# A change to a kernel

A Trainium2 kernel in raw Bass. Each change is traced through the code before it is run; then its result is given, and at the end why.

## The inputs

From the reference program:

~~~python
D_MODEL = 1024
BATCH = 1
SEQ = 1024
DEPTH = 2
POOL_WINDOWS = (2, 4, 8, 16)
N_POOL_GROUPS = 4
POOL_GROUP = D_MODEL // N_POOL_GROUPS
HEAD_DIM = 64
N_HEADS = D_MODEL // HEAD_DIM
N_KV_HEADS = 4
GROUP_SIZE = N_HEADS // N_KV_HEADS
N_BRANCH = 3
CMP_LEN = 32
CMP_STRIDE = 16
CMP_HIDDEN = 4 * HEAD_DIM
SLC_LEN = 64
N_SEL = 4
WINDOW = 256
Q_BLOCK = 128
FORCED_SCORE = 1.0e4
N_BUCKETS = 32
MAX_DISTANCE = 128
D_FF = (7 * D_MODEL) // 2
N_EXPERTS = 8
TOP_K = 2
EPS = 1e-6
NEG = -1e30
TINY = 1e-30
kernel_name = "yoco_pool_nsa_moe_hybrid"
_drawn_inputs = setup_inputs
def setup_inputs(seed: int = 0) -> dict:
    key = jax.random.key(seed)
    ks = iter(jax.random.split(key, 32))
    f32 = jnp.float32
    def nrm(shape, fan_in):
        return jax.random.normal(next(ks), shape, f32) * (fan_in ** -0.5)
    def gain(shape):
        return 1.0 + 0.05 * jax.random.normal(next(ks), shape, f32)
    n_a = DEPTH // 2
    n_b = DEPTH - n_a
    n_dense = (DEPTH + 1) // 2
    n_moe = DEPTH // 2
    HD = N_HEADS * HEAD_DIM
    return {
        "x": jax.random.normal(next(ks), (BATCH, SEQ, D_MODEL), f32),
        "rel_bias": 0.5 * jax.random.normal(next(ks), (N_BUCKETS, N_HEADS), f32),
        "norm_mix": gain((DEPTH, D_MODEL)),
        "norm_ffn": gain((DEPTH, D_MODEL)),
        "pool_w": nrm((n_a, N_POOL_GROUPS, POOL_GROUP, POOL_GROUP), POOL_GROUP),
        "pool_scale": gain((n_a, D_MODEL)),
        "norm_kv": gain((D_MODEL,)),
        "w_kv": nrm((D_MODEL, 2 * N_BRANCH * N_KV_HEADS * HEAD_DIM), D_MODEL),
        "g_k": gain((N_BRANCH, HEAD_DIM)),
        "cmp_pos": 0.1 * jax.random.normal(next(ks), (2, CMP_LEN, HEAD_DIM), f32),
        "cmp_w1": nrm((2, CMP_LEN * HEAD_DIM, CMP_HIDDEN), CMP_LEN * HEAD_DIM),
        "cmp_w2": nrm((2, CMP_HIDDEN, HEAD_DIM), CMP_HIDDEN),
        "w_qg": nrm((n_b, D_MODEL, HD + N_BRANCH * N_HEADS), D_MODEL),
        "g_q": gain((n_b, HEAD_DIM)),
        "w_o": nrm((n_b, HD, D_MODEL), HD),
        "ffn_wg": nrm((n_dense, D_MODEL, D_FF), D_MODEL),
        "ffn_wu": nrm((n_dense, D_MODEL, D_FF), D_MODEL),
        "ffn_wd": nrm((n_dense, D_FF, D_MODEL), D_FF),
        "router": nrm((n_moe, D_MODEL, N_EXPERTS), D_MODEL),
        "moe_wg": nrm((n_moe, N_EXPERTS, D_MODEL, D_FF), D_MODEL),
        "moe_wu": nrm((n_moe, N_EXPERTS, D_MODEL, D_FF), D_MODEL),
        "moe_wd": nrm((n_moe, N_EXPERTS, D_FF, D_MODEL), D_FF),
    }
def setup_inputs(seed=0):
    import zlib
    import numpy as np
    out = dict(_drawn_inputs(seed))
    spreads = {}
    factors = {'norm_kv': 2.702, 'g_k': 4.384, 'g_q': 4.023}
    for name, (base, spread) in spreads.items():
        noise = np.random.default_rng([zlib.crc32(name.encode()), seed]).standard_normal(out[name].shape)
        drawn = base * np.exp(spread * noise) if base else spread * noise
        out[name] = __import__('jax').numpy.asarray(drawn.astype(out[name].dtype))
    for name, factor in factors.items():
        out[name] = (out[name] * factor).astype(out[name].dtype)
    return out
~~~

## The kernel

This version passes the check below. Parts that the changes do not touch are left out, as marked.

~~~python
import concourse.bass as bass
from concourse import mybir
from contextlib import ExitStack, contextmanager
F32, F32R, I32, U32 = mybir.dt.float32, mybir.dt.float32r, mybir.dt.int32, mybir.dt.uint32
ALU, ACT, AX = mybir.AluOpType, mybir.ActivationFunctionType, mybir.AxisListType
SEQ, TILES, EPS = 1024, 8, 1e-6
N_GRP, GRP = 4, 256
N_EXP = 8
N_HEADS, N_KV, DH = 16, 4, 64
N_BUCKETS = 32
NEG, LOWEST = -1e30, -3.0e38
NEAR, CB = 384, 120
VEC = NEAR + 16 * 128
MAX_JOBS, JOB_COUNT_AT, WIDTH_ENDS_AT, WIDTH_COUNTS_AT = 13, 56, 56, 62
JOB_WIDTHS, LONGEST, RECORD_WORDS = (128, 224, 256, 320, 352, 384), 3, 68
# ... lines 16 to 21 left out
def phase_semaphores(nc):
    taken = []
    def new(name):
        taken.append(nc.alloc_semaphore(name))
# ... lines 26 to 29 left out
P = 128
D = 1024
KT = D // P
FF = 3584
MT = FF // P
GROUP = 2
# ... lines 36 to 38 left out
SEGMENTS = 7
def swiglu_jobs(nc, name, wgu, wd, jobs, n_jobs, gather, put, stores, last_base, ident, widths, row_weights):
    CAP = -(-max(widths) // P)
    with ExitStack() as ctx:
        new_semaphore = ctx.enter_context(phase_semaphores(nc))
        def sb(n, shape, dt=F32):
            return ctx.enter_context(nc.sbuf_tensor(f"{name}_{n}", shape, dt))
        def sem(n):
            return new_semaphore(f"{name}_{n}")
        stage, gu_raw = sb("stage", [P, CAP, D]), [sb(f"gu_raw{r}", [P, 2 * D]) for r in range(4)]
        s_gu_loaded = [sem(f"gu_loaded{r}") for r in range(4)]
# ... lines 50 to 55 left out
        wd_raw = [sb(f"wd_raw{s}", [P, GROUP, D]) for s in range(2)]
# ... lines 57 to 59 left out
        hid = [sb(f"hid{s}", [P, CAP * P]) for s in range(2)]
# ... lines 61 to 67 left out
        s_wd_loaded = [sem(f"wd_loaded{s}") for s in range(2)]
# ... lines 69 to 97 left out
        def each_width(eng, body):
            for c in reversed(range(len(widths))):
# ... lines 100 to 102 left out
                with eng.Else():
                    end = eng.value_load(jobs[0:1, WIDTH_ENDS_AT + c:WIDTH_ENDS_AT + c + 1], min_val=0, max_val=MAX_JOBS)
                    first = 0
                    if c + 1 < len(widths):
                        first = eng.value_load(jobs[0:1, WIDTH_ENDS_AT + c + 1:WIDTH_ENDS_AT + c + 2], min_val=0, max_val=MAX_JOBS)
# ... lines 108 to 111 left out
        def _(sp):
# ... lines 113 to 119 left out
            def load_down(ws, j, q, b):
                sp.wait_ge(s_wd_lo, j * NG + q + 1)
                src = wd[bass.ds((ws * NG + q) * GROUP * P, GROUP * P), :]
                sp.dma_start(wd_raw[b][:, :, :], src.rearrange("(a p) d -> p a d", p=P)).then_inc(s_wd_loaded[b], 16)
            first = source(0)
# ... lines 125 to 173 left out
        def _(act):
# ... lines 175 to 186 left out
            def one_job(j, W):
                def job(W):
# ... lines 189 to 215 left out
                    def turned(m, q, s, b):
# ... lines 217 to 237 left out
        def _(dve):
# ... lines 239 to 255 left out
            def one_job(j, W):
                def job(W):
                    tiles = -(-W // P)
                    unit = 12 // tiles
                    def product(N, s):
                        dve.wait_ge(s_silu, N + 1)
                        dve.wait_ge(s_gu, N + 3)
                        dve.tensor_tensor(hid[s][:, 0:W], act_gate[s][:, 0:W],
                                          gate_ps[s][:, W:2 * W] if W == P else up_ps[s][:, 0:W], ALU.mult).then_inc(s_hid, 1)
# ... lines 265 to 316 left out
        def _(pe):
# ... lines 318 to 328 left out
            def one_job(j, W):
                def job(W):
                    tiles = -(-W // P)
                    unit = 12 // tiles
                    def gate_up(n, s):
                        N = j * MT + n
# ... lines 335 to 358 left out
                    def turn_hidden(n, s):
                        N = j * MT + n
# ... lines 361 to 407 left out
        self.eng, self.sem, self.base, self.n = eng, sem, base, 0
# ... lines 409 to 412 left out
def row_rstd(pool, chain, rstd, sums, width, minus_half):
    chain.step(pool.tensor_scalar(rstd, sums, 1.0 / width, EPS, ALU.mult, ALU.add))
# ... lines 415 to 421 left out
    tile(TILES - 2, 0)
    tile(TILES - 1, 1)
def begun(i, n):
# ... lines 425 to 431 stand in the diff
        new_semaphore = ctx.enter_context(phase_semaphores(nc))
        def sb(n, shape, dt=F32):
            return ctx.enter_context(nc.sbuf_tensor(f"pool_{n}", shape, dt))
        def sem(n):
            return new_semaphore(f"pool_{n}")
# ... lines 437 to 448 left out
        d_ps = [ctx.enter_context(nc.psum_tensor(f"pool_d{s}", [P, KT, P], F32)) for s in range(2)]
        y_ps = [ctx.enter_context(nc.psum_tensor(f"pool_y{s}", [P, D], F32)) for s in range(2)]
        s_x = [sem(f"x{i}") for i in range(TILES)]
        s_band, s_g_mix, s_w, s_g_scale, s_g_ffn = (sem(n) for n in ("band", "g_mix", "w", "g_scale", "g_ffn"))
# ... lines 453 to 459 stand in the diff
        spans = [(a, min(a + 512, VEC)) for a in range(0, VEC, 512)]
        vec_ps = [d_ps[n // 2][:, 4 * (n % 2):4 * (n % 2) + 4, :].rearrange("p c n -> p (c n)") for n in range(4)] + [y_ps[0][:, 0:512]]
        def rows(dram, i):
            return dram[i * P:(i + 1) * P, :]
        @block.sync
        def _(sp):
            sp.dma_start(xt[0][:, :], rows(x, 0)).then_inc(s_x[0], 16)
            sp.dma_start(g_mix[:, :], broadcast_rows(gain_mix, D)).then_inc(s_g_mix, 16)
            sp.dma_start(band[:, :, :, :], bands).then_inc(s_band, 16)
            sp.dma_start(xt[1][:, :], rows(x, 1)).then_inc(s_x[1], 16)
            sp.dma_start(w[:, :, :, :], pool_w.rearrange("g (k p) d -> p g k d", p=P)).then_inc(s_w, 16)
            sp.dma_start(xt[2][:, :], rows(x, 2)).then_inc(s_x[2], 16)
            sp.dma_start(g_scale[:, :], broadcast_rows(pool_scale, D)).then_inc(s_g_scale, 16)
            sp.dma_start(g_ffn[:, :], broadcast_rows(gain_ffn, D)).then_inc(s_g_ffn, 16)
# ... lines 474 to 540 left out
        def _(dve):
# ... lines 542 to 547 left out
                dve.scalar_tensor_tensor(out=xh[i % 4][:, :], in0=xt[i][:, :], scalar=rs_x[:, i:i + 1], in1=g_mix[:, :],
                                         op0=ALU.mult, op1=ALU.mult).then_inc(s_xh, 1)
            def normed_mid(i):
# ... lines 551 to 556 stand in the diff
            dve.wait_ge(s_g_ffn, 16)
            for i in range(TILES):
                if i + 2 < TILES:
# ... lines 560 to 565 left out
                if i >= 3:
                    dve.wait_ge(s_hf, i - 2)
                    dve.wait_ge(s_mid_out[i % 3], 16 * (i // 3))
                Chain(dve, s_scaled, i).step(dve.tensor_tensor(mid[i % 3][:, :], y_ps[i % 2][:, :], g_scale[:, :], ALU.mult))
# ... lines 570 to 576 stand in the diff
                pe.wait_ge(s_xh, i + 1)
                if i >= 2:
                    pe.wait_ge(s_diff, i - 1)
# ... lines 580 to 602 left out
                mix(i)
            pe.wait_ge(s_table, 32)
            pe.wait_ge(s_neg, 1)
# ... lines 606 to 617 stand in the diff
    CHUNKS = 7 * SEGMENTS
    with ExitStack() as ctx:
        new_semaphore = ctx.enter_context(phase_semaphores(nc))
        def sb(stack, n, shape, dt=F32):
# ... lines 622 to 652 stand in the diff
        s_hid_out = [sem(f"hid_out{s}") for s in range(2)]
        s_raw = [sem(f"raw{r}") for r in range(4)]
        s_hi, s_lo, s_chunk, s_bank, s_taken, s_y = (sem(n) for n in ("hi_done", "lo_done", "chunk", "bank", "taken", "y_made"))
        block = ctx.enter_context(nc.Block())
        def weights(n, p):
            if p in SUM_NO:
                return w_sum[p][:, :]
# ... lines 660 to 669 stand in the diff
            return {p: ps[3 * (j % 2) + b] for b, of in enumerate(((1, 2), (6, 7, 4), (5, 3))) for p in of}
        def down_banks(n):
            return [ps[b] for b in ((0, 1, 2, 6), (3, 4, 5, 7))[n % 2]]
        def pair_stored(eng, q):
            eng.wait_ge(s_hid_out[q % 2], 48 * (q // 2 + 1))
        hid_rows = hid_parts.rearrange("(a c p) (h n) -> c h p a n", a=7, c=SEGMENTS, n=W)
        wd_rows = wd_parts.rearrange("(a c p) (h n) -> c h p a n", a=4, c=SEGMENTS, n=W)
        @block.sync
        def _(sp):
            def load_gate_up(n):
                for p in (1, 2, 4):
                    sp.wait_ge(s_wlo[p], n - 1)
                sp.wait_ge(s_sum, 4 * (n - 1))
                sp.dma_start(gu_raw[n % 2], wgu[n * P:(n + 1) * P, :]).then_inc(s_gu_loaded[n % 2], 16)
            def load_down(q):
                if q:
                    sp.wait_ge(s_wd_sum, 4 * q)
                else:
                    sp.wait_ge(s_turned, 28)
                sp.dma_start(wd_raw, wd[2 * q * P:(2 * q + 2) * P, :].rearrange("(a p) (h n) -> p a h n", p=P, n=W)).then_inc(s_wd_loaded, 16)
            def store_down_sums(q):
                sp.wait_ge(s_wd_sum, 4 * q + 4)
                sp.dma_start(wd_rows[q // 2, q % 2], wd_sum).then_inc(s_wd_out, 16)
# ... lines 693 to 699 left out
            def load_chunk(x):
# ... lines 701 to 713 left out
                sp.dma_start(a_raw[r][:, :, :], hid_parts[(a * SEGMENTS + c) * P:(a * SEGMENTS + c + 1) * P, :]
                             .rearrange("p (h n) -> p h n", n=W)).then_inc(s_raw[r], 16)
                if p <= 3:
                    odd, half = {1: (0, 0), 2: (1, 0), 3: (1, 1)}[p]
                    of = wd[4 * c * P:4 * (c + 1) * P, half * W:(half + 1) * W].rearrange("(h e p) n -> e p h n", h=2, e=2)[odd]
                else:
                    sp.wait_ge(s_wd_out, 16 * PAIRS)
                    t = (5, 6, 7, 4).index(p)
                    of = wd_parts[(t * SEGMENTS + c) * P:(t * SEGMENTS + c + 1) * P, :].rearrange("p (h n) -> p h n", n=W)
                sp.dma_start(b_raw[r][:, :, :], of).then_inc(s_raw[r], 16)
            load_down(0)
            for j in range(MT):
                if j + 2 < MT:
# ... lines 727 to 738 stand in the diff
            sp.wait_ge(s_y_first, 16 * TILES)
# ... lines 740 to 782 stand in the diff
                    pool.dma_start(y[(first + t) * P:(first + t + 1) * P, half * W:(half + 1) * W], of[:, t, :]).then_inc(done, 16)
            store_y(0, y_11, 0, 0, s_y_first)
            store_y(1, y_22, 4, 1, s_y_last)
            store_y(2, y_12, 0, 1, s_y_first)
            store_y(3, y_sum, 4, 0, s_y_last)
        @block.scalar
        def _(act):
            def rows_hi(kind):
                for u, p, i in units()[4 * kind:4 * kind + 4]:
                    act.wait_ge(s_turned, u + 1)
                    act.copy(h_hi[p][:, :, i * P:(i + 1) * P], turn_bank(u)).then_inc(s_h_hi, 1)
            def weights_hi(n, p):
                if n:
                    act.wait_ge(s_done[p], n)
                if p in SUM_NO:
                    act.wait_ge(s_sum, 4 * n + SUM_NO[p])
                else:
                    act.wait_ge(s_gu_loaded[n % 2], 16 * (n // 2 + 1))
                act.copy(w_hi[p][:, :, :].rearrange("p k n -> p (k n)"), weights(n, p)).then_inc(s_whi[p], 1)
            def take_p1(j):
                act.wait_ge(s_done[1], j + 1)
                if j:
                    act.wait_ge(s_hid_1, j)
                act.copy(up_1[:, :], banks(j)[1][:, :]).then_inc(s_r1, 1)
            def first_gate(j):
                act.wait_ge(s_done[2], j + 1)
                if j:
                    act.wait_ge(s_hid_1, j)
                act.activation(act_1[:, :], banks(j)[1][:, :], ACT.Silu).then_inc(s_act_1, 1)
            def last_gate(j):
                act.wait_ge(s_gate_2, j + 1)
                act.activation(gate_2[:, :], gate_2[:, :], ACT.Silu).then_inc(s_act_2, 1)
            def chunk_hi(x):
                z, r = x % 3, x % 4
                act.wait_ge(s_raw[r], 32 * (x // 4 + 1))
                if x < 3:
                    act.wait_ge(s_done[(5, 7, 2)[z]], MT)
# ... lines 820 to 824 left out
                        act.wait_ge(s_chunk, (SEGMENTS - 1) * n + c + 1)
                act.copy(a_hi[z][:, :, :], a_raw[r][:, :, :]).then_inc(s_hi, 1)
# ... lines 827 to 845 stand in the diff
                    take_p1(j)
                if more:
                    weights_hi(j + 1, 1)
                    weights_hi(j + 1, 6)
                    weights_hi(j + 1, 5)
                    weights_hi(j + 1, 7)
                else:
                    chunk_hi(0)
                first_gate(j)
# ... lines 855 to 865 stand in the diff
        def _(dve):
            def rows_lo(kind):
                for u, p, i in units()[4 * kind:4 * kind + 4]:
                    dve.wait_ge(s_h_hi, u + 1)
                    part = (slice(None), slice(None), slice(i * P, (i + 1) * P))
                    dve.tensor_tensor(h_lo[p][part], turn_bank(u), h_hi[p][part], ALU.subtract).then_inc(s_h_lo, 1)
            def weights_lo(n, p):
                dve.wait_ge(s_whi[p], n + 1)
                dve.tensor_tensor(w_lo[p][:, :, :].rearrange("p k n -> p (k n)"), weights(n, p),
                                  w_hi[p][:, :, :].rearrange("p k n -> p (k n)"), ALU.subtract).then_inc(s_wlo[p], 1)
            def sums(n, which):
                a11, a12, a21, a22 = (gu_raw[n % 2][:, at * W:(at + 1) * W] for at in range(4))
                if 1 in which:
                    dve.wait_ge(s_gu_loaded[n % 2], 16 * (n // 2 + 1))
                    dve.tensor_tensor(w_sum[5][:, :], a21, a22, ALU.add).then_inc(s_sum, 1)
                    dve.wait_ge(s_sum, 4 * n + 1)
                    dve.tensor_tensor(w_sum[6][:, :], w_sum[5][:, :], a11, ALU.subtract).then_inc(s_sum, 1)
                if 3 in which:
                    dve.tensor_tensor(w_sum[7][:, :], a11, a21, ALU.subtract).then_inc(s_sum, 1)
                    dve.wait_ge(s_sum, 4 * n + 2)
                    dve.tensor_tensor(w_sum[3][:, :], a12, w_sum[6][:, :], ALU.subtract).then_inc(s_sum, 1)
            def take_p6(j):
                if j:
                    dve.wait_ge(s_hid_2, j)
                dve.wait_ge(s_r1, j + 1)
                dve.wait_ge(s_done[6], j + 1)
                dve.tensor_tensor(gate_2[:, :], banks(j)[6][:, :], up_1[:, :], ALU.add).then_inc(s_u2, 1)
# ... lines 893 to 895 left out
            def take_p5(j):
                dve.wait_ge(s_done[5], j + 1)
                dve.wait_ge(s_u3, j + 1)
                dve.tensor_tensor(up_2[:, :], banks(j)[5][:, :], up_2[:, :], ALU.add).then_inc(s_up_2, 1)
            def take_p4(j):
                dve.wait_ge(s_done[4], j + 1)
                dve.tensor_tensor(up_1[:, :], banks(j)[4][:, :], up_1[:, :], ALU.add).then_inc(s_up_1, 1)
            def take_p3(j):
                dve.wait_ge(s_done[3], j + 1)
                dve.tensor_tensor(gate_2[:, :], banks(j)[3][:, :], gate_2[:, :], ALU.add).then_inc(s_gate_2, 1)
            def first_hidden(j):
                dve.wait_ge(s_act_1, j + 1)
                dve.wait_ge(s_up_1, j + 1)
                if j % 2 == 0 and j:
                    dve.wait_ge(s_hid_sum, 2 * j)
                    pair_stored(dve, j // 2 - 1)
                dve.tensor_tensor(hid[:, j % 2, 0, :], act_1[:, :], up_1[:, :], ALU.mult).then_inc(s_hid_1, 1)
            def last_hidden(j):
# ... lines 914 to 919 stand in the diff
                dve.tensor_tensor(a_lo[z][:, :, :], a_raw[r][:, :, :], a_hi[z][:, :, :], ALU.subtract)
                dve.wait_ge(s_hi, 2 * x + 2)
                dve.tensor_tensor(b_lo[z][:, :, :], b_raw[r][:, :, :], b_hi[z][:, :, :], ALU.subtract).then_inc(s_lo, 1)
            def take_sums(n):
                if n == 0:
                    pair_stored(dve, PAIRS - 2)
                    pair_stored(dve, PAIRS - 1)
                    dve.wait_ge(s_wd_out, 16 * PAIRS)
                for t in range(4):
# ... lines 929 to 936 left out
                    elif DOWN[n] == 6:
                        dve.tensor_tensor(y_sum[:, t, :], out, y_sum[:, t, :], ALU.add).then_inc(s_taken, 1)
                    elif DOWN[n] == 5:
                        dve.tensor_tensor(y_12[:, t, :], out, y_sum[:, t, :], ALU.add).then_inc(s_taken, 1)
                    elif DOWN[n] == 7:
                        dve.tensor_tensor(y_22[:, t, :], out, y_12[:, t, :], ALU.add).then_inc(s_y, 1)
                        dve.tensor_tensor(y_sum[:, t, :], out, y_sum[:, t, :], ALU.add).then_inc(s_taken, 1)
                    elif DOWN[n] == 3:
                        dve.tensor_tensor(y_12[:, t, :], out, y_12[:, t, :], ALU.add).then_inc(s_taken, 1)
                        dve.wait_ge(s_taken, 4 * n + t + 1)
                        dve.sem_inc(s_y, 1)
                    else:
# ... lines 949 to 969 stand in the diff
                    sums(j + 1, (1,))
                    weights_lo(j + 1, 1)
# ... lines 972 to 987 stand in the diff
                    weights_lo(j + 1, 4)
# ... lines 989 to 997 stand in the diff
                if c == 2 and n:
                    take_sums(n - 1)
            take_sums(6)
        @block.tensor
        def _(pe):
            def turn(kind):
# ... lines 1004 to 1018 stand in the diff
                    pe.wait_ge({1: s_act_1, 6: s_up_1, 5: s_gate_2}[p], j - 1)
                if not opens:
                    pe.wait_ge({2: s_r1, 7: s_u2, 4: s_u3, 3: s_up_2}[p], j + 1)
                for k in range(HK):
                    pe.matmul(bank[:, :], w_hi[p][:, k, :], h_hi[p][:, k, :], start=(opens and k == 0), stop=False, skip_group_check=True)
                    pe.matmul(bank[:, :], w_hi[p][:, k, :], h_lo[p][:, k, :], start=False, stop=False, skip_group_check=True)
                    last = pe.matmul(bank[:, :], w_lo[p][:, k, :], h_hi[p][:, k, :], start=False, stop=(k == HK - 1), skip_group_check=True)
                last.then_inc(s_done[p], 1)
            def down(x):
# ... lines 1028 to 1030 left out
                if c == 0 and n < 2:
                    for taken in (s_act_1, s_up_1, s_gate_2):
                        pe.wait_ge(taken, MT - 1 + n)
                elif c == 0:
                    pe.wait_ge(s_taken, 4 * (n - 1))
                last_chunk = c == SEGMENTS - 1
                for t, a in [(t, a) for t in range(4) for a in range(2)] if last_chunk else [(t, a) for a in range(2) for t in range(4)]:
                    out, rows = down_banks(n)[t][:, :], slice(t * P, (t + 1) * P)
                    stop = last_chunk and a == 1
                    pe.matmul(out, a_hi[z][:, a, rows], b_hi[z][:, a, :], start=(c == 0 and a == 0), stop=False)
                    pe.matmul(out, a_hi[z][:, a, rows], b_lo[z][:, a, :], start=False, stop=False)
                    last = pe.matmul(out, a_lo[z][:, a, rows], b_hi[z][:, a, :], start=False, stop=stop)
                    if stop:
                        last.then_inc(s_bank, 1)
# ... lines 1045 to 1063 stand in the diff
def project_heads(nc, x_mid, y_ffn, w_kvq, w_gate, chunk_gains, k_gain, ident, x1, qkv, kt_dram, qt_dram, gates, raw, w_lo1,
                  side_loads, late_loads, first_sum, s_x_first, s_raw_first, s_y_last):
    C, NC = 512, 5
    HK = KT // 2
    NG3 = 3 * N_HEADS
    STEPS, HEAD_STEPS = NC * TILES, range(TILES, NC * TILES)
    with ExitStack() as ctx:
        new_semaphore = ctx.enter_context(phase_semaphores(nc))
        def sb(n, shape, dt=F32):
            return ctx.enter_context(nc.sbuf_tensor(f"kvq_{n}", shape, dt))
        def sem(n):
            return new_semaphore(f"kvq_{n}")
        work = [first_sum[:, 0:D], sb("work1", [P, D])[:, :], first_sum[:, D:2 * D], sb("work3", [P, D])[:, :]]
        xt_hi, xt_lo = sb("xt_hi", [P, KT, SEQ], F32R), sb("xt_lo", [P, KT, SEQ], F32R)
        w_hi = [sb(f"hi{s}", [P, KT, C], F32R) for s in range(2)]
        w_lo = [sb("lo0", [P, KT, C], F32R), w_lo1]
        at, bt = work[0:2], work[2:4]
# ... lines 1081 to 1092 left out
        t_ps = [ctx.enter_context(nc.psum_tensor(f"kvq_t{s}", [P, KT, P], F32)) for s in range(2)]
        s_gain, s_kg, s_gate_w, s_half, s_seen, s_side = (sem(n) for n in ("gain", "kg", "gate_w", "half", "seen", "side"))
# ... lines 1095 to 1097 left out
        s_whi, s_wlo, s_mm, s_free, s_out_made = (sem(n) for n in ("whi", "wlo", "mm", "free", "out_made"))
        s_ot = [sem(f"ot{s}") for s in range(2)]
        s_hsq, s_hsum, s_hrs, s_scaled, s_norm, s_hhi, s_hlo, s_htr, s_tout_made = (
            sem(n) for n in ("head_sq", "head_sum", "head_rs", "scaled", "norm", "head_hi", "head_lo", "head_tr", "tout_made"))
        s_tout = [sem(f"tout{s}") for s in range(2)]
        s_pool, s_late = sem("pool"), sem("late")
# ... lines 1104 to 1295 left out
        def _(dve):
# ... lines 1297 to 1328 left out
            def scale_heads(n):
# ... lines 1330 to 1332 left out
                last = dve.tensor_tensor(nrm_heads(s, heads), acc[n % 4][:, 0:heads * DH].rearrange("p (h d) -> p h d", d=DH),
# ... lines 1334 to 1470 left out
def compress_keys(nc, zrow, first_w1, pos, w1, w2, kc_gain, ident, kct, vc, gates, load_q):
    NBL = 64
    with ExitStack() as ctx:
        new_semaphore = ctx.enter_context(phase_semaphores(nc))
        def sb(n, shape, dt=F32):
            return ctx.enter_context(nc.sbuf_tensor(f"cmp_{n}", shape, dt))
        def sem(n):
            return new_semaphore(f"cmp_{n}")
# ... lines 1479 to 1492 left out
        t_ps = [ctx.enter_context(nc.psum_tensor(f"cmp_t{s}", [P, MP], F32)) for s in range(4)]
        h_ps = [ctx.enter_context(nc.psum_tensor(f"cmp_h{s}", [P, N_KV, NBL], F32)) for s in range(2)]
        o_ps = [ctx.enter_context(nc.psum_tensor(f"cmp_o{s}", [NBL, N_KV, DH], F32)) for s in range(2)]
        s_const, s_half, s_zero = sem("const"), sem("half"), sem("zero")
        s_tr, s_zt, s_blk, s_h, s_hid, s_o, s_fin = (sem(n) for n in ("tr", "zt", "blk", "h", "hid", "o", "fin"))
        s_chain, s_pool, s_ss, s_rs, s_norm, s_st, s_ktr = (
            sem(n) for n in ("chain", "pool", "ss", "rs", "norm", "st", "ktr"))
# ... lines 1500 to 1502 left out
        turned = [t_ps[g // 2][:, (g % 2) * NBL:(g % 2 + 1) * NBL] for g in range(N_KV)]
# ... lines 1504 to 1628 left out
    first, last = (P * min(n, parts - 4) // (parts - 4) for n in (part, part + 1))
# ... lines 1630 to 1643 left out
        def sb(n, shape, dt=F32):
            return ctx.enter_context(nc.sbuf_tensor(f"att_{n}", shape, dt))
        def sem(n):
            return new_semaphore(f"att_{n}")
# ... lines 1648 to 1656 left out
        far_min, neg_max, sums, scale = sb("far_min", [P, 8]), sb("neg_max", [P, 8]), sb("sums", [P, 8]), sb("scale", [P, 8])
# ... lines 1658 to 1674 left out
        s_chain = sem("chain")
# ... lines 1676 to 2044 left out
def project_out(nc, ot_rows, w_o, x1, gain, router_gain, router, ident, x2_rows, h_rows, consts, before, token_ids, jobs, slot_ids, slot_to,
                slot_weights, shared, s_wo_first, s_ot_out):
    C, HK = 512, KT // 2
    E3 = LONGEST * N_EXP
    NR, NW = MAX_JOBS + 1, len(JOB_WIDTHS)
    with ExitStack() as ctx:
        new_semaphore = ctx.enter_context(phase_semaphores(nc))
        def sb(n, shape, dt=F32):
            return ctx.enter_context(nc.sbuf_tensor(f"out_{n}", shape, dt))
        def sem(n):
            return new_semaphore(f"out_{n}")
        w_raw = [shared[:, :].rearrange("p (k n) -> p k n", k=HK)] + [sb(f"w_raw{n}", [P, HK, C]) for n in range(1, 4)]
        w_hi, w_lo = sb("w_hi", [P, 2, KT, C], F32R), sb("w_lo", [P, 2, KT, C], F32R)
# ... lines 2058 to 2078 left out
        left, above = sb("left", [P, N_EXP, LONGEST]), sb("above", [P, NW, E3])
        level, height, code, key, order = (sb(n, [P, E3]) for n in ("level", "height", "code", "key", "order"))
        square, at = sb("square", [P, E3, E3]), sb("at", [P, NR, E3])
# ... lines 2082 to 2084 left out
        t_ps = ctx.enter_context(nc.psum_tensor("out_t", [P, KT, P], F32))
        small = ctx.enter_context(nc.psum_tensor("out_small", [P, 3, N_EXP], F32))
        id_ps = ctx.enter_context(nc.psum_tensor("out_id", [P, 3, SLOT_TILES], F32))
# ... lines 2088 to 2090 left out
        s_g, s_r, s_half, s_seen, s_chain, s_rstd = (sem(n) for n in ("g", "r", "half", "seen", "chain", "rstd"))
        s_whi, s_wlo, s_othi, s_otlo, s_mm, s_x2, s_sq, s_rs, s_h, s_t, s_xT, s_l = (
# ... lines 2093 to 2174 left out
        def _(act):
            def weights_hi(n):
                c, half = divmod(n, 2)
                act.wait_ge(s_w[n], 16)
                act.copy(w_hi[:, c, half * HK:(half + 1) * HK, :], w_raw[n][:, :, :]).then_inc(s_whi, 1)
            def rows_hi(i):
                act.wait_ge(s_ot[i % 2], 16 * (i // 2 + 1))
                if i >= 2:
                    act.wait_ge(s_mm, 2 * (i - 1))
                act.copy(ot_hi[i % 2][:, :, :], ot[i % 2][:, :, :]).then_inc(s_othi, 1)
            def turned(i):
# ... lines 2186 to 2214 left out
        def _(dve):
            chain = Chain(dve, s_chain, 0)
            def weights_lo(n):
                c, half = divmod(n, 2)
                part = (slice(None), c, slice(half * HK, (half + 1) * HK))
                dve.wait_ge(s_whi, n + 1)
                dve.tensor_tensor(w_lo[part], w_raw[n][:, :, :], w_hi[part], ALU.subtract).then_inc(s_wlo, 1)
            def rows_lo(i):
                dve.wait_ge(s_othi, i + 1)
                dve.tensor_tensor(ot_lo[i % 2][:, :, :], ot[i % 2][:, :, :], ot_hi[i % 2][:, :, :], ALU.subtract).then_inc(s_otlo, 1)
# ... lines 2225 to 2314 left out
            chain.step(dve.scalar_tensor_tensor(out=key[:, :], in0=level[:, :], scalar=float(E3), in1=const("index"),
                                                op0=ALU.mult, op1=ALU.subtract))
# ... lines 2317 to 2329 left out
            to, of = decoded(0)
            chain.step(dve.tensor_scalar(to, of, 12, None, ALU.logical_shift_right))
            to, of = decoded(1)
            chain.step(dve.tensor_scalar(to, of, 4, 63, ALU.logical_shift_right, ALU.bitwise_and))
            to, of = decoded(2)
# ... lines 2335 to 2348 left out
        def _(pe):
            def multiply(i, c, ks):
# ... lines 2351 to 2356 left out
                for k in ks:
# ... lines 2358 to 2361 left out
                    product = pe.matmul(out, ot_lo[s][:, k, :], w_hi[:, c, k, :], start=False, stop=(k == KT - 1))
                if ks[-1] == KT - 1:
                    product.then_inc(s_mm, 1)
            def turn(i, half):
                pe.wait_ge(s_x2, 2 * i + half + 1)
                if i:
                    pe.wait_ge(s_xT, 2 * (i - 1) + half + 1)
                for k in range(half * HK, (half + 1) * HK):
                    turned = pe.transpose(t_ps[:, k, :], x2[i % 3][:, k * P:(k + 1) * P], ident)
                turned.then_inc(s_t, 1)
# ... lines 2372 to 2389 left out
            def slot_tokens(i):
                pe.wait_ge(s_hot, 8 * (i + 1))
                for choice in range(2):
                    product = pe.matmul(id_ps[:, :, :], in_tile[:, i % 2, choice, :], tile_ids[:, i % 2, choice, :, :],
# ... lines 2394 to 2419 left out
def trunk(nc, x, onehot, rel_bias, gain_mix0, gain_ffn0, gain_ffn1, pool_w, pool_scale, chunk_gains, w_kvq, w_gate, k_gains,
          cmp_pos, cmp_w1, cmp_w2, w_o, ffn_wgu, ffn_wd, router_gain, router, moe_wgu, moe_wd, bands, identity, win_mask,
          sel_const, row_valid, route_const, before, token_ids, out):
    def dram(name, shape, dt=F32):
        return nc.dram_tensor(name, shape, dt, kind="Internal").ap()
    x_mid, y_ffn, x1 = (dram(n, [SEQ, D]) for n in ("x_mid", "y_ffn", "x1"))
    hid_parts, wd_parts = dram("hid_parts", [7 * SEGMENTS * P, D]), dram("wd_parts", [4 * SEGMENTS * P, D])
# ... lines 2427 to 2432 left out
    with ExitStack() as whole:
        def sb(stack, name, shape, dt=F32):
            return stack.enter_context(nc.sbuf_tensor(name, shape, dt))
        ident_t = sb(whole, "ident", [P, P])
        ident = ident_t[:, :]
# ... lines 2438 to 2440 left out
        s_gu_first = [nc.alloc_semaphore(f"gu_first{s}") for s in range(2)]
        s_x_first, s_raw_first, s_wo_first = (nc.alloc_semaphore(n) for n in ("x_first", "raw_first", "wo_first"))
        s_y_first, s_y_last = (nc.alloc_semaphore(n) for n in ("y_first", "y_last"))
# ... lines 2444 to 2458 stand in the diff
            cmpb = sb(att, "cmpb", [P, N_HEADS, CB])
            gates = sb(att, "gates", [P, TILES, 3 * N_HEADS])
            kct = sb(att, "kct", [P, N_KV, P])
# ... lines 2462 to 2468 left out
            with ExitStack() as early:
# ... lines 2470 to 2533 left out
def shape_constants():
# ... lines 2535 to 2548 left out
    bands = np.zeros((P, 3, N_GRP, P), f)
# ... lines 2550 to 2578 left out
def kernel(x, rel_bias, norm_mix, norm_ffn, pool_w, pool_scale, norm_kv, w_kv, g_k, cmp_pos, cmp_w1, cmp_w2, w_qg, g_q,
# ... lines 2580 to 2610 left out
    for name in _INS:
        v = np.ascontiguousarray(arrays[name])
        ins[f"in_{name}"] = v
        args.append(nc.dram_tensor(f"in_{name}", v.shape, mybir.dt.from_np(v.dtype), kind="ExternalInput").ap())
# ... lines 2615 to 2618 left out
~~~

## The check

Each version is built for the chip and then run in the instruction-level simulator with its race detector on. The run must end, and the outputs must be finite and agree with the reference within bounds. A version can fail by a data race, a semaphore race, a deadlock, NaN or inf, wrong values, a read of memory that it has not written, or a refusal by the build. The simulator fills memory that was never written with NaN and refuses most reads of bytes that still belong to an earlier tile. The race detector takes semaphore waits and drains, with what follows from them, as order. Queue order serves between TensorE's matmuls and transposes, except in the row-tile case below; on another engine it does not order a compute instruction's write after an earlier compute instruction's read, whatever the distance. It also counts as data races, when nothing orders them, two engines on one PSUM bank and 32-partition quadrant, reads included; two matmuls from different row tiles of one tiling mode into one bank and quadrant; and two Pool instructions in which different Q7 cores both read or both write the same 16 partitions, the cores being counted from each operand's start partition. A wait on an engine's compute instruction covers its earlier compute instructions. Most reads of SBUF or PSUM bytes last written under another tensor's name are refused, padding included.

## Change 1, to the kernel above

~~~diff
--- before.py
+++ after.py
@@ -425,7 +425,7 @@
     return not isinstance(i, int) or i >= n
 def broadcast_rows(vector, n):
     return vector.to_broadcast([P, n])
-def pool_mixer(nc, x, gain_mix, gain_ffn, pool_scale, pool_w, bands, x_mid, h_rows, identity, ident,
+def pool_mixer(nc, x, gain_mix, gain_ffn, pool_scale, pool_w, bands, x_mid, h_rows, h_parts, identity, ident,
                k_gains, k_gain_dram, rel_bias, onehot, vec_dram, ffn_wgu, gu_raw, s_gu_loaded):
     NB1, NK = N_BUCKETS + 1, (2 * N_KV + 1) * DH
     with ExitStack() as ctx:
@@ -453,7 +453,7 @@
         s_small, s_gains, s_table, s_neg, s_product, s_vec_mm, s_vec_made, s_stored = (
             sem(n) for n in ("small", "gains", "table", "neg", "product", "vec_mm", "vec_made", "stored"))
         s_mid_out = [sem(f"mid_out{s}") for s in range(3)]
-        s_half, s_seen, s_pool, s_scaled = (sem(n) for n in ("half", "seen", "chain", "scaled"))
+        s_half, s_seen, s_pool, s_scaled, s_parts = (sem(n) for n in ("half", "seen", "chain", "scaled", "parts"))
         s_sq_x, s_rs_x, s_xh, s_d, s_diff, s_y, s_mid, s_sq_mid, s_rs_mid, s_hf = (
             sem(n) for n in ("sq_x", "rs_x", "xh", "d", "diff", "y", "mid", "sq_mid", "rs_mid", "hf"))
         block = ctx.enter_context(nc.Block())
@@ -551,6 +551,17 @@
                 dve.wait_ge(s_rs_mid, i + 1)
                 dve.scalar_tensor_tensor(out=h_rows[:, i, :], in0=mid[i % 3][:, :], scalar=rs_mid[:, i:i + 1], in1=g_ffn[:, :],
                                          op0=ALU.mult, op1=ALU.mult).then_inc(s_hf, 1)
+            def row_parts(i):
+                first, second = h_rows[:, i, 0:D // 2], h_rows[:, i, D // 2:D]
+                late_first, late_second = h_rows[:, i + 4, 0:D // 2], h_rows[:, i + 4, D // 2:D]
+                t1, t2, t3, t4 = (h_parts[p][:, i, :] for p in (5, 6, 7, 4))
+                dve.wait_ge(s_hf, i + 5)
+                dve.tensor_tensor(t1, late_first, first, ALU.subtract).then_inc(s_parts, 1)
+                dve.tensor_tensor(t3, late_second, late_first, ALU.subtract).then_inc(s_parts, 1)
+                dve.wait_ge(s_parts, 4 * i + 1)
+                dve.tensor_tensor(t2, late_second, t1, ALU.subtract).then_inc(s_parts, 1)
+                dve.wait_ge(s_parts, 4 * i + 3)
+                dve.tensor_tensor(t4, second, t2, ALU.subtract).then_inc(s_parts, 1)
             normed_x(0)
             normed_x(1)
             dve.wait_ge(s_g_scale, 16)
@@ -570,7 +581,10 @@
                 dve.tensor_tensor(mid[i % 3][:, :], mid[i % 3][:, :], xt[i][:, :], ALU.add).then_inc(s_mid, 1)
                 if i:
                     normed_mid(i - 1)
+                if i >= 5:
+                    row_parts(i - 5)
             normed_mid(TILES - 1)
+            row_parts(3)
         @block.tensor
         def _(pe):
             def smooth(i):
@@ -606,12 +620,11 @@
             pe.wait_ge(s_mid, TILES - 1)
             for n, (a, b) in enumerate(spans):
                 pe.matmul(vec_ps[n][0:N_HEADS, 0:b - a], tab[:, :], hot[:, a:b], start=True, stop=True).then_inc(s_vec_mm, 1)
-def dense_ffn(nc, h_rows, gu_raw, s_gu_loaded, wgu, wd, hid_parts, wd_parts, y, ident, next_loads, s_y_first, s_y_last):
+def dense_ffn(nc, h_rows, h_parts, gu_raw, s_gu_loaded, wgu, wd, hid_parts, wd_parts, y, ident, next_loads, s_y_first, s_y_last):
     W = 512
     HK = KT // 2
     PAIRS = MT // 2
-    FIRST, REST = (1, 5, 6, 2, 7, 4, 3), (1, 6, 5, 7, 2, 4, 3)
-    TURNED = (1, 3, 2, 5, 7, 6, 4)
+    ORDER = (1, 6, 5, 7, 2, 4, 3)
     SUM_NO = {5: 1, 6: 2, 7: 3, 3: 4}
     DOWN = (1, 2, 6, 5, 7, 3, 4)
     HID_PART = {1: 0, 2: 1, 4: 2, 5: 3, 6: 4, 7: 5, 3: 6}
@@ -622,31 +635,34 @@
             return stack.enter_context(nc.sbuf_tensor(f"ffn_{n}", shape, dt))
         def sem(n):
             return new_semaphore(f"ffn_{n}")
-        w_hi = {p: sb(ctx, f"w_hi{p}", [P, HK, P], F32R) for p in REST}
-        w_lo = {p: sb(ctx, f"w_lo{p}", [P, HK, P], F32R) for p in REST}
-        w_sum = {p: sb(ctx, f"w_sum{p}", [P, W]) for p in SUM_NO}
-        act_1, up_1, gate_2, up_2 = (sb(ctx, n, [P, W]) for n in ("act_1", "up_1", "gate_2", "up_2"))
         with ExitStack() as above:
             h_hi, h_lo = {}, {}
-            for p in REST:
-                h_hi[p], h_lo[p] = sb(above, f"h_hi{p}", [P, HK, W], F32R), sb(above, f"h_lo{p}", [P, HK, W], F32R)
+            for n in ("hi2", "hi4", "hi3", "lo3", "hi1", "lo1", "hi6", "lo6", "hi5", "lo5", "hi7", "lo7", "lo2", "lo4"):
+                (h_hi if n[:2] == "hi" else h_lo)[int(n[2])] = sb(above, f"h_{n}", [P, HK, W], F32R)
+        a_hi, a_lo, b_hi, b_lo = {}, {}, {}, {}
+        a_hi[2], a_lo[2] = (sb(ctx, f"{n}2", [P, 2, W], F32R) for n in ("a_hi", "a_lo"))
+        sb(ctx, "between", [P, 3 * HK, W])
         a_raw, b_raw = [], []
         for r in range(4):
             a_raw.append(sb(ctx, f"a_raw{r}", [P, 2, W]))
             b_raw.append(sb(ctx, f"b_raw{r}", [P, 2, W]))
-        a_hi, a_lo, b_hi, b_lo = [], [], [], []
-        for z in range(3):
-            for n, of in (("a_hi", a_hi), ("a_lo", a_lo), ("b_hi", b_hi), ("b_lo", b_lo)):
-                of.append(sb(ctx, f"{n}{z}", [P, 2, W], F32R))
+        for z in range(2):
+            a_hi[z], a_lo[z], b_hi[z], b_lo[z] = (sb(ctx, f"{n}{z}", [P, 2, W], F32R) for n in ("a_hi", "a_lo", "b_hi", "b_lo"))
+        b_hi[2], b_lo[2] = (sb(ctx, f"{n}2", [P, 2, W], F32R) for n in ("b_hi", "b_lo"))
+        sb(ctx, "behind", [P, HK, W])
+        w_hi = {p: sb(ctx, f"w_hi{p}", [P, HK, P], F32R) for p in ORDER}
+        w_lo = {p: sb(ctx, f"w_lo{p}", [P, HK, P], F32R) for p in ORDER}
+        w_sum = {p: sb(ctx, f"w_sum{p}", [P, W]) for p in SUM_NO}
+        act_1, up_1, gate_2, up_2 = (sb(ctx, n, [P, W]) for n in ("act_1", "up_1", "gate_2", "up_2"))
         quarter = [h_rows[:, 2 * n:2 * n + 2, :] for n in range(4)]
         hid = quarter[0].rearrange("p a (h n) -> p a h n", n=W)
         hid_sum, wd_sum = (quarter[n].rearrange("p a (h n) -> p (a h) n", n=W) for n in (1, 3))
         wd_raw = quarter[2].rearrange("p a (h n) -> p a h n", n=W)
         y_sum, y_12, y_11, y_22 = (q.rearrange("p a (h n) -> p (a h) n", n=W) for q in quarter)
         ps = [ctx.enter_context(nc.psum_tensor(f"ffn_ps{b}", [P, W], F32)) for b in range(8)]
-        s_turned, s_made, s_h_hi, s_h_lo = (sem(n) for n in ("turned", "made", "h_hi_done", "h_lo_done"))
+        s_turned, s_h_hi, s_h_lo = (sem(n) for n in ("turned", "h_hi_done", "h_lo_done"))
         s_sum = sem("sum")
-        s_whi, s_wlo, s_done = ({p: sem(f"{n}{p}") for p in REST} for n in ("w_hi_done", "w_lo_done", "product"))
+        s_whi, s_wlo, s_done = ({p: sem(f"{n}{p}") for p in ORDER} for n in ("w_hi_done", "w_lo_done", "product"))
         s_r1, s_u2, s_u3, s_up_1, s_up_2, s_gate_2 = (sem(n) for n in ("r1", "u2", "u3", "up_1", "up_2", "gate_2"))
         s_act_1, s_act_2, s_hid_1, s_hid_2 = (sem(n) for n in ("act_1", "act_2", "hid_1", "hid_2"))
         s_hid_sum, s_wd_sum, s_wd_loaded, s_wd_out = (sem(n) for n in ("hid_sum", "wd_sum", "wd_loaded", "wd_out"))
@@ -660,10 +676,12 @@
             at = {1: 0, 2: 1, 4: 3}[p]
             return gu_raw[n % 2][:, at * W:(at + 1) * W]
         def row_part(p, i):
-            tile, at = {1: (0, 0), 3: (4, W), 2: (0, W), 5: (0, 0), 7: (4, 0), 6: (4, W), 4: (0, W)}[p]
+            if p in h_parts:
+                return h_parts[p][:, i, :]
+            tile, at = {1: (0, 0), 2: (0, W), 3: (4, W)}[p]
             return h_rows[:, tile + i, at:at + W]
         def units():
-            return [(u, TURNED[u // 4], u % 4) for u in range(28)]
+            return [(u, ORDER[u // 4], u % 4) for u in range(28)]
         def turn_bank(u):
             return ps[4 + u % 4][:, :].rearrange("p (k n) -> p k n", n=P)
         def banks(j):
@@ -727,12 +745,12 @@
                     load_gate_up(j + 2)
                 if j % 2 == 0 and j:
                     store_hidden(j // 2 - 1)
-                if j % 2:
+                if j % 2 and j + 1 < MT:
                     store_down_sums(j // 2)
-                    if j // 2 + 1 < PAIRS:
-                        load_down(j // 2 + 1)
+                    load_down(j // 2 + 1)
             for x in range(4):
                 load_chunk(x)
+            store_down_sums(PAIRS - 1)
             store_hidden(PAIRS - 1)
             for x in range(4, CHUNKS):
                 load_chunk(x)
@@ -740,43 +758,6 @@
             next_loads(sp)
         @block.gpsimd
         def _(pool):
-            def combine(out, a, b, op, done):
-                pool.tensor_tensor(out, a, b, op).then_inc(done, 1)
-            for n, (p, a, b, turned) in enumerate(((5, 7, 1, 0), (7, 3, 7, None), (6, 3, 5, 1), (4, 2, 6, 2))):
-                for i in range(4):
-                    if turned is not None:
-                        pool.wait_ge(s_turned, 4 * turned + i + 1)
-                    if n:
-                        pool.wait_ge(s_made, 4 * n)
-                    combine(row_part(p, i), row_part(a, i), row_part(b, i), ALU.subtract, s_made)
-            def down_sums(q):
-                pool.wait_ge(s_wd_loaded, 16 * (q + 1))
-                if q:
-                    pool.wait_ge(s_wd_out, 16 * q)
-                b11, b12, b21, b22 = (wd_raw[:, a, h, :] for a in range(2) for h in range(2))
-                t1, t2, t3, t4 = (wd_sum[:, t, :] for t in range(4))
-                combine(t1, b12, b11, ALU.subtract, s_wd_sum)
-                pool.wait_ge(s_wd_sum, 4 * q + 1)
-                combine(t2, b22, t1, ALU.subtract, s_wd_sum)
-                combine(t3, b22, b12, ALU.subtract, s_wd_sum)
-                pool.wait_ge(s_wd_sum, 4 * q + 2)
-                combine(t4, b21, t2, ALU.subtract, s_wd_sum)
-            def hidden_sums(q):
-                pool.wait_ge(s_hid_1, 2 * q + 2)
-                pool.wait_ge(s_hid_2, 2 * q + 2)
-                if q:
-                    pair_stored(pool, q - 1)
-                a11, a21, a12, a22 = (hid[:, a, h, :] for a in range(2) for h in range(2))
-                s1, s2, s3, s4 = (hid_sum[:, t, :] for t in range(4))
-                combine(s1, a21, a22, ALU.add, s_hid_sum)
-                pool.wait_ge(s_hid_sum, 4 * q + 1)
-                combine(s2, s1, a11, ALU.subtract, s_hid_sum)
-                combine(s3, a11, a21, ALU.subtract, s_hid_sum)
-                pool.wait_ge(s_hid_sum, 4 * q + 2)
-                combine(s4, a12, s2, ALU.subtract, s_hid_sum)
-            for q in range(PAIRS):
-                down_sums(q)
-                hidden_sums(q)
             def store_y(n, of, first, half, done):
                 for t in range(4):
                     pool.wait_ge(s_y, 4 * n + t + 1)
@@ -827,19 +808,11 @@
                 act.copy(b_hi[z][:, :, :], b_raw[r][:, :, :]).then_inc(s_hi, 1)
             rows_hi(0)
             weights_hi(0, 1)
-            rows_hi(1)
-            rows_hi(2)
-            weights_hi(0, 5)
-            rows_hi(3)
-            take_p1(0)
-            weights_hi(0, 6)
-            rows_hi(4)
-            rows_hi(5)
-            weights_hi(0, 2)
-            weights_hi(0, 7)
-            weights_hi(0, 4)
-            rows_hi(6)
-            weights_hi(0, 3)
+            for kind in range(1, 7):
+                rows_hi(kind)
+                weights_hi(0, ORDER[kind])
+                if kind == 2:
+                    take_p1(0)
             for j in range(MT):
                 more = j + 1 < MT
                 if j:
@@ -855,11 +828,10 @@
                 if more:
                     weights_hi(j + 1, 2)
                     weights_hi(j + 1, 4)
+                    weights_hi(j + 1, 3)
                 else:
                     chunk_hi(1)
                 last_gate(j)
-                if more:
-                    weights_hi(j + 1, 3)
             for x in range(2, CHUNKS):
                 chunk_hi(x)
         @block.vector
@@ -914,6 +886,32 @@
                 dve.wait_ge(s_act_2, j + 1)
                 dve.wait_ge(s_up_2, j + 1)
                 dve.tensor_tensor(hid[:, j % 2, 1, :], gate_2[:, :], up_2[:, :], ALU.mult).then_inc(s_hid_2, 1)
+            def down_sum(q, n):
+                dve.wait_ge(s_wd_loaded, 16 * (q + 1))
+                if q:
+                    dve.wait_ge(s_wd_out, 16 * q)
+                if n in (1, 3):
+                    dve.wait_ge(s_wd_sum, 4 * q + (n + 1) // 2)
+                b11, b12, b21, b22 = (wd_raw[:, a, h, :] for a in range(2) for h in range(2))
+                t1, t2, t3, t4 = (wd_sum[:, t, :] for t in range(4))
+                to, of, less = ((t1, b12, b11), (t2, b22, t1), (t3, b22, b12), (t4, b21, t2))[n]
+                dve.tensor_tensor(to, of, less, ALU.subtract).then_inc(s_wd_sum, 1)
+            def hidden_sum(q, n):
+                if n == 0 and q:
+                    pair_stored(dve, q - 1)
+                if n == 0:
+                    dve.wait_ge(s_hid_2, 2 * q + 2)
+                if n in (1, 3):
+                    dve.wait_ge(s_hid_sum, 4 * q + (n + 1) // 2)
+                a11, a21, a12, a22 = (hid[:, a, h, :] for a in range(2) for h in range(2))
+                s1, s2, s3, s4 = (hid_sum[:, t, :] for t in range(4))
+                to, a, b = ((s1, a21, a22), (s2, s1, a11), (s3, a11, a21), (s4, a12, s2))[n]
+                dve.tensor_tensor(to, a, b, ALU.add if n == 0 else ALU.subtract).then_inc(s_hid_sum, 1)
+            def side_sum(j, n):
+                if j % 2:
+                    down_sum(j // 2, n)
+                elif j:
+                    hidden_sum(j // 2 - 1, n)
             def chunk_lo(x):
                 z, r = x % 3, x % 4
                 dve.wait_ge(s_hi, 2 * x + 1)
@@ -949,21 +947,12 @@
                         dve.tensor_tensor(y_sum[:, t, :], out, y_sum[:, t, :], ALU.add).then_inc(s_y, 1)
             rows_lo(0)
             weights_lo(0, 1)
-            rows_lo(1)
-            sums(0, (1,))
-            rows_lo(2)
-            weights_lo(0, 5)
-            rows_lo(3)
-            sums(0, (3,))
-            weights_lo(0, 6)
-            rows_lo(4)
-            rows_lo(5)
-            weights_lo(0, 2)
-            weights_lo(0, 7)
-            weights_lo(0, 4)
-            take_p6(0)
-            rows_lo(6)
-            weights_lo(0, 3)
+            sums(0, (1, 3))
+            for kind in range(1, 7):
+                rows_lo(kind)
+                weights_lo(0, ORDER[kind])
+                if kind == 3:
+                    take_p6(0)
             for j in range(MT):
                 more = j + 1 < MT
                 if more:
@@ -972,16 +961,20 @@
                 if j:
                     take_p6(j)
                 if more:
+                    sums(j + 1, (3,))
                     weights_lo(j + 1, 6)
-                    sums(j + 1, (3,))
                     weights_lo(j + 1, 5)
+                side_sum(j, 1)
                 take_p7(j)
                 take_p5(j)
                 if more:
                     weights_lo(j + 1, 7)
-                    weights_lo(j + 1, 2)
                 else:
                     chunk_lo(0)
+                side_sum(j, 2)
+                side_sum(j, 3)
+                if more:
+                    weights_lo(j + 1, 2)
                 take_p4(j)
                 first_hidden(j)
                 if more:
@@ -989,9 +982,13 @@
                 else:
                     chunk_lo(1)
                 take_p3(j)
+                if more:
+                    weights_lo(j + 1, 3)
                 last_hidden(j)
                 if more:
-                    weights_lo(j + 1, 3)
+                    side_sum(j + 1, 0)
+            for n in range(4):
+                hidden_sum(PAIRS - 1, n)
             for x in range(2, CHUNKS):
                 chunk_lo(x)
                 n, c = divmod(x, SEGMENTS)
@@ -1004,15 +1001,13 @@
                 for u, p, i in units()[4 * kind:4 * kind + 4]:
                     if u >= 4:
                         pe.wait_ge(s_h_lo, u - 3)
-                    if kind >= 3:
-                        pe.wait_ge(s_made, u - 11)
                     for k in range(HK):
                         last = pe.transpose(turn_bank(u)[:, k, :], row_part(p, i)[:, k * P:(k + 1) * P], ident)
                     last.then_inc(s_turned, 1)
             def product(j, p):
                 bank = banks(j)[p]
                 if j == 0:
-                    pe.wait_ge(s_h_lo, 4 * TURNED.index(p) + 4)
+                    pe.wait_ge(s_h_lo, 4 * ORDER.index(p) + 4)
                 pe.wait_ge(s_wlo[p], j + 1)
                 opens = p in (1, 6, 5)
                 if opens and j >= 2:
@@ -1045,19 +1040,12 @@
                 if not last_chunk:
                     last.then_inc(s_chunk, 1)
             turn(0)
-            turn(1)
-            product(0, 1)
-            turn(2)
-            turn(3)
-            product(0, 5)
-            turn(4)
-            turn(5)
-            product(0, 6)
-            turn(6)
-            for p in (2, 7, 4, 3):
-                product(0, p)
+            for kind in range(1, 7):
+                turn(kind)
+                product(0, ORDER[kind - 1])
+            product(0, 3)
             for j in range(1, MT):
-                for p in REST:
+                for p in ORDER:
                     product(j, p)
             for x in range(CHUNKS):
                 down(x)
@@ -2444,15 +2432,18 @@
         gu_raw = [first_sum[:, :], shared[:, :]]
         fore = whole.enter_context(ExitStack())
         h_rows = sb(fore, "h_rows", [P, TILES, D])
-        pool_mixer(nc, x, gain_mix0, gain_ffn0, pool_scale, pool_w, bands, x_mid, h_rows, identity, ident,
+        parts = fore.enter_context(ExitStack())
+        h_parts = {p: sb(parts, f"h_part{p}", [P, TILES // 2, D // 2]) for p in (5, 6, 4, 7)}
+        pool_mixer(nc, x, gain_mix0, gain_ffn0, pool_scale, pool_w, bands, x_mid, h_rows, h_parts, identity, ident,
                    k_gains, k_gain_dram, rel_bias, onehot, bias_vec, ffn_wgu, gu_raw, s_gu_first)
+        parts.close()
         def first_sum_inputs(sp):
             sp.dma_start(first_sum[:, 0:D], x_mid[0:P, :]).then_inc(s_x_first, 16)
             sp.dma_start(first_sum[:, D:2 * D], y_ffn[0:P, :]).then_inc(s_x_first, 16)
             sp.dma_start(shared[:, :], w_kvq[0:P, 0:2 * D]).then_inc(s_raw_first, 16)
         def first_out_weights(sp):
             sp.dma_start(shared[:, :], w_o[0:P, 0:2 * D]).then_inc(s_wo_first, 16)
-        dense_ffn(nc, h_rows, gu_raw, s_gu_first, ffn_wgu, ffn_wd, hid_parts, wd_parts, y_ffn, ident, first_sum_inputs, s_y_first, s_y_last)
+        dense_ffn(nc, h_rows, h_parts, gu_raw, s_gu_first, ffn_wgu, ffn_wd, hid_parts, wd_parts, y_ffn, ident, first_sum_inputs, s_y_first, s_y_last)
         fore.close()
         with ExitStack() as att:
             win = sb(att, "win", [P, N_HEADS, 3 * P])
~~~

### Trace

1. The diff in order.
- `pool_mixer` takes `h_parts`, adds semaphore `s_parts` and a DVE `row_parts(i)`, run at i=5,6,7 and once after the loop.
- `dense_ffn` takes `h_parts`; `FIRST/REST/TURNED` become one `ORDER=(1,6,5,7,2,4,3)`.
- SBUF order: the `h_hi/h_lo` overlay is now first, chunk buffers lie over it with fillers, and `w_*`, `act_1` and the rest come behind.
- `s_made` goes; `row_part` reads `h_parts` for 5,6,7,4.
- SP: the last `store_down_sums` moves behind `load_chunk(0..3)`.
- Pool loses `combine`, `down_sums`, `hidden_sums`; DVE gains `down_sum`, `hidden_sum`, `side_sum`.
- ACT, DVE and PE prologues are regular loops; the `weights_*(j+1,3)`, `weights_lo(j+1,2)` and `sums(j+1,(3,))` calls move.
- `trunk` allocates four `h_part` tensors on `parts`, closed before `dense_ffn`.

2. Are the row combinations the same? Old: 5 = row 7 − row 1, where 7 was `(4,0)` and 1 `(0,0)`, so late_first − first. New `t1` is that, into part 5. Old 7 = late_second − late_first = `t3`; old 6 = late_second − t1 = `t2`; old 4 = second − t2 = `t4`. The mapping `(5, 6, 7, 4)` to t1..t4 agrees.

3. Order inside `row_parts`. At i=5, `normed_mid(4)` raises `s_hf` to 5, and `row_parts(0)` waits for 0+5 and reads tiles 0 and 4. At i=7 `row_parts(2)` waits 7; after `normed_mid(7)`, `row_parts(3)` waits 8. `s_parts`: t1 makes 4i+1, t3 4i+2; t2 reads t1 behind `4*i+1`; t2 makes 4i+3 and t4 waits for it. The Trainium skill's VectorE page says same-engine read-after-write needs such a wait, and each is there. h_parts are written once, so there is no later write to order.

4. Space. Each h tensor is 4×512×4 = 8 KiB, fourteen make 112 KiB. `w_hi`, `w_lo` 14 each, `w_sum` 8, four others 8: 44 KiB. The old total was the same 156. The pool phase grows by 32 KiB; its own tensor list is in lines left out, so that total cannot be formed.

5. Overlay of h_parts, which stay in use after `parts.close()`. Offsets above h_rows: parts 5,6,4,7 at 0,8,16,24 KiB; hi2, hi4, hi3, lo3 at 0,8,16,24. Is any part overwritten before its transposes? Units per kind: 1:0-3, 6:4-7, 5:8-11, 7:12-15, 2:16-19, 4:20-23, 3:24-27.
- hi2 over part 5: ACT's first write follows `s_turned` 17, the last read is unit 11.
- hi4 over part 6: write after 21, last read unit 7.
- hi3 over part 4: write after 25, last read unit 23, whose count is 24.
- lo3 over part 7: DVE waits `s_h_hi` 25, which followed `s_turned` 25; last read unit 15.
Every read meets bytes written under the h_part name. It closes.

6. Overlay of the chunk buffers. a_hi2/a_lo2 at 0-8 over hi2; `between` 24 KiB to 32; a_raw/b_raw 32-64 over hi1, lo1, hi6, lo6; z=0 64-80 over hi5, lo5; z=1 80-96 over hi7, lo7; b_hi2/b_lo2 96-104 over lo2; `behind` over lo4. The visible guard `s_done[(5, 7, 2)[z]]` at MT matches each z. The raw buffers lie over parts 1 and 6 as in the old layout (hi1, lo1, hi6, lo6 came first there too), so the unprinted guard in lines 701-713 faces the same tenants.

7. Prologue. PE: turn(0), turn(1), product(0,1), turn(2), product(0,6), and so on. product(0,7) after turn(4) needs `s_u2` 1: DVE's `take_p6(0)` after kind 3, which needs `s_r1` from ACT's `take_p1(0)` after kind 2 and `s_done[6]`; both precede. product(0,4) after turn(6) needs `s_u3` 1 from `take_p7(0)` in loop j=0. DVE gets there through rows_lo(6), which needs turn(6) behind products 7 and 2, through lo(0,3), and through lo(1,1),(1,6),(1,5), which wait for products 1,6,5. ACT's hi(1,7) needs `s_done[7]`, already issued. No cycle. PSUM: products at j=0 use banks 0-2, turns 4-7; product(1,·) on 3-5 follows product(0,3), which waited `s_h_lo` 28.

8. Steady loop, middle trip j. ACT: take_p1, hi 1,6,5,7, first_gate, hi 2,4,3, last_gate. hi(j+1,3) waits `s_done[3]` j+1, from product(j,3), which needs `s_up_2` j+1 from take_p5(j). DVE's lo(j+1,3) sits between take_p3 and last_hidden; last_gate needs only take_p3. No circle. Does the early `sums(j+1,(3,))` overwrite w_sum[7] or [3] under a read? lo(j,7) and lo(j,3) are earlier DVE reads, and `sums(j+1,(1,))` waits on its own `4*n+1`, covering them; ACT's reads precede them through `s_whi`. For w_sum[5], last_hidden(j−1)'s `s_up_2` wait covers lo(j,5).

9. Side sums. End of j=0: down_sum(0,0); j=1: n=1,2,3; end of j=1: hidden_sum(0,0) behind `s_hid_2` 2, which last_hidden(1) has just made; j=2: n=1..3, then first_hidden(2) waits `s_hid_sum` 4, then `pair_stored(0)`. SP at j=2 does load_gate_up(4), which needs `s_wlo` 3 and `s_sum` 12, made in DVE's j=1, then store_hidden(0). For q: down_sum(q,0) at the end of j=2q needs load_down(q) and store q−1, both on SP at 2q−1 behind `s_wd_sum` 4q. Waits for n=1 and 3 are 4q+1 and 4q+2, the counts of t1/s1 and t2/s2. Dropping the `s_hid_1` wait is covered, since hid_2 follows hid_1 on DVE. wd_sum lies over h_rows tiles 6-7; the load waits `s_turned` 28, so the turns are past.

10. Tail. At j=27 DVE needs chunk_lo(0) before side_sum(27,2). Would SP be blocked on store_down_sums(13)? It now follows load_chunk(0..3), so chunk 0 loads first; then n=2,3 bring `s_wd_sum` to 56. load_down(13) was issued at j=25. hidden_sum(13,0..3) precedes chunk_lo(2), and store_hidden(13) precedes load_chunk(4). take_sums(0) waits both pair stores and `s_wd_out` 224, which order the y writes after the DVE reads of hid, wd_raw and wd_sum.

11. Semaphore counts. Stores q and q+1 on `s_wd_out` are separated by down_sum(q+1,0)'s wait; loads on `s_wd_loaded` likewise; `s_hid_out` keeps its two slots. No removed name is left in printed code.

12. The riskiest access is PE reading h_part4 just before hi3 takes its bytes, closed by ACT's wait for `s_turned` 25. What remains open is only the unprinted pool-phase space. The forecast is a pass.

Verdict before the run: it passes the check (chance of passing: 86 in 100).

### Result

The version passed the check. It also gave the right result on a Trainium2 chip.

## Why change 1 passed

A near version deadlocked:

~~~text
DeadlockException: Deadlock detected!
simulate(): machine quiescent with 7 timeline(s) still parked — deadlock:
  Core 0: DVE waits for ACT, ACT waits for SP, SP waits for DVE.
  The program has branches, so an instruction said to be still to come may never run.
  Core 0: DVE is stuck at I-3658 (TensorTensor, kernel.py:918): ffn_hi_done (Sem154) is 0 and must be >= 1. ACT I-1977 (TensorCopy, kernel.py:807) would add 1, but comes 1 instruction after I-1976, where ACT is stuck; 97 more instructions would add to it.
[cut]
~~~

From that version to this one:

~~~diff
--- before.py
+++ after.py
@@ -746,10 +746,10 @@
                 if j % 2 == 0 and j:
                     store_hidden(j // 2 - 1)
-                if j % 2:
+                if j % 2 and j + 1 < MT:
                     store_down_sums(j // 2)
-                    if j // 2 + 1 < PAIRS:
-                        load_down(j // 2 + 1)
+                    load_down(j // 2 + 1)
             for x in range(4):
                 load_chunk(x)
+            store_down_sums(PAIRS - 1)
             store_hidden(PAIRS - 1)
             for x in range(4, CHUNKS):
~~~

The weakest place is the turn from the last gate/up trip to the chunk phase. With the sums moved from Pool to DVE, DVE in trip j=27 issues `chunk_lo(0)` before `side_sum(j, 2)` and `side_sum(j, 3)`. At that point only two sums of `down_sum(13, ·)` have been issued, so `s_wd_sum` can reach at most 54.

`store_down_sums(13)` waits for 56. The passing version keeps it out of trip 27 with `if j % 2 and j + 1 < MT:` and puts `store_down_sums(PAIRS - 1)` behind the first four `load_chunk(x)`. Chunk 0 therefore loads, `chunk_hi(0)` copies, `chunk_lo(0)` runs, and DVE goes on to the two missing sums.

The near version stored inside `if j % 2:`, ahead of those loads. The message shows DVE stuck at I-3658 on `ffn_hi_done`, which is `s_hi`, at 0 for 1. I-1977 would raise it, and with the 97 further instructions that makes 98 increments, two for each of the 49 chunks. ACT's I-1976 is likely the `s_raw` wait and SP's stop likely the wait for 56; the message names neither semaphore. The rule comes from code and message: an engine's queue stops at an unmet wait, so a wait must not stand ahead of work that its own increment needs.

The trace in hindsight. Step 10 decided it: it asked "Would SP be blocked on store_down_sums(13)?" and closed it by the moved store, with `s_wd_sum` reaching 56 from n=2 and 3. Recounted, 52 + 4 = 56 and `s_wd_out` 16 × 14 = 224 hold, as do the `s_turned` counts 17, 21 and 25 in step 5 and the 112 KiB overlay.

One false phrase, in step 12: "What remains open is only the unprinted pool-phase space". Step 6 also rested on left-out lines, the guard of the raw buffers before their first load. The pass settles both doubts for this build and run. Step 12 also ranked the `h_part4` read as riskiest, while the near version broke at step 10's place.

To carry over. When sums move from one engine to another that also feeds a later phase, check at the last trip that no store waiting for those sums stands in a queue ahead of the loads which the new engine must consume before it finishes them.
